# A change to a kernel

A Trainium2 kernel in raw Bass. Each change is traced through the code before it is run; then its result is given, and at the end why.

## The inputs

From the reference program:

~~~python
D_MODEL = 1024
BATCH = 1
SEQ = 256
DEPTH = 2
DEC_BATCH = 1
DEC_SEQ = 1024
PAST_LEN = 256
GRID_W = 64
N_EVEN = (DEPTH + 1) // 2
N_ODD = DEPTH // 2
A_WIDTH = D_MODEL // 2
A_GROUPS = 4
A_GROUP_DIM = A_WIDTH // A_GROUPS
CHUNK = 128
B_HEADS = 4
B_DK = (D_MODEL // 2) // B_HEADS
B_DV = (D_MODEL // 2) // B_HEADS
RET_CHUNK = 128
ROPE_BASE = 10000.0
ROPE_PAIRS_AXIS = B_DK // 4
POOL_WINDOWS = (2, 4, 8, 16)
POOL_GROUPS = len(POOL_WINDOWS)
POOL_DIM = D_MODEL // POOL_GROUPS
D_FF = 4 * D_MODEL
EPS = 1e-6
QK_W = B_HEADS * B_DK
V_W = B_HEADS * B_DV
IN_SPLITS = (A_WIDTH, 2 * A_WIDTH, 2 * A_WIDTH + QK_W, 2 * A_WIDTH + 2 * QK_W,
             2 * A_WIDTH + 2 * QK_W + V_W, 2 * A_WIDTH + 2 * QK_W + 2 * V_W)
IN_WIDTH = 2 * A_WIDTH + 2 * QK_W + 3 * V_W
OUT_WIDTH = A_WIDTH + V_W
kernel_name = "hybrid_gmlp_retention_pool_diffusion_step"
_drawn_inputs = setup_inputs
def setup_inputs(seed: int = 0) -> dict:
    key = jax.random.key(seed)
    ks = jax.random.split(key, 24)
    f32 = jnp.float32
    nrm = lambda k, shape, s: jax.random.normal(k, shape, f32) * s
    gammas = 1.0 - 2.0 ** (-5.0 - jnp.arange(B_HEADS, dtype=f32))
    decay_base = jnp.log(-jnp.log(gammas))
    return {
        "x_prompt": nrm(ks[0], (BATCH, SEQ, D_MODEL), 1.0),
        "x_sample": nrm(ks[1], (DEC_BATCH, DEC_SEQ, D_MODEL), 1.0),
        "state_ret": nrm(ks[2], (DEC_BATCH, N_EVEN, 2, B_HEADS, B_DK, B_DV), 0.5),
        "c": nrm(ks[3], (DEC_BATCH, D_MODEL), 1.0),
        "c_ctx": nrm(ks[4], (D_MODEL,), 1.0),
        "ada_w": nrm(ks[5], (DEPTH, D_MODEL, 6 * D_MODEL), 0.5 * D_MODEL ** -0.5),
        "ada_b": nrm(ks[6], (DEPTH, 6 * D_MODEL), 0.01),
        "norm_mix": 1.0 + nrm(ks[7], (DEPTH, D_MODEL), 0.05),
        "norm_mlp": 1.0 + nrm(ks[8], (DEPTH, D_MODEL), 0.05),
        "mlp_w1": nrm(ks[9], (DEPTH, D_MODEL, D_FF), D_MODEL ** -0.5),
        "mlp_w2": nrm(ks[10], (DEPTH, D_FF, D_MODEL), D_FF ** -0.5),
        "ev_w_in": nrm(ks[11], (N_EVEN, D_MODEL, IN_WIDTH), D_MODEL ** -0.5),
        "ev_w_s": nrm(ks[12], (N_EVEN, A_GROUPS, CHUNK, CHUNK), CHUNK ** -0.5),
        "ev_b_s": 1.0 + nrm(ks[13], (N_EVEN, A_GROUPS, CHUNK), 0.1),
        "ev_vnorm": 1.0 + nrm(ks[14], (N_EVEN, A_GROUPS, A_GROUP_DIM), 0.05),
        "ev_decay": decay_base[None, None, :] + nrm(ks[15], (N_EVEN, 2, B_HEADS), 0.1),
        "ev_w_out": nrm(ks[16], (N_EVEN, OUT_WIDTH, D_MODEL), OUT_WIDTH ** -0.5),
        "od_w_pool": nrm(ks[17], (N_ODD, POOL_GROUPS, POOL_DIM, POOL_DIM), POOL_DIM ** -0.5),
        "od_pool_scale": 1.0 + nrm(ks[18], (N_ODD, D_MODEL), 0.1),
        "final_norm": 1.0 + nrm(ks[19], (D_MODEL,), 0.05),
    }
def setup_inputs(seed=0):
    import zlib
    import numpy as np
    out = dict(_drawn_inputs(seed))
    spreads = {}
    factors = {'ev_b_s': 3.946,
     'ev_vnorm': 7.988,
     'state_ret': 2.749,
     'norm_mlp': 2.959,
     'od_pool_scale': 3.259}
    for name, (base, spread) in spreads.items():
        noise = np.random.default_rng([zlib.crc32(name.encode()), seed]).standard_normal(out[name].shape)
        drawn = base * np.exp(spread * noise) if base else spread * noise
        out[name] = __import__('jax').numpy.asarray(drawn.astype(out[name].dtype))
    for name, factor in factors.items():
        out[name] = (out[name] * factor).astype(out[name].dtype)
    return out
~~~

## The kernel

This version passes the check below. Parts that the changes do not touch are left out, as marked.

~~~python
import numpy as np
import concourse.bass as bass
from concourse import mybir
F32 = mybir.dt.float32
F32R = mybir.dt.float32r
ALU = mybir.AluOpType
ACT = mybir.ActivationFunctionType
P = 128
D = 1024
DT = D // P
SAMPLE, PROMPT = 1024, 256
T = SAMPLE + PROMPT
# ... lines 13 to 20 left out
NMOD = 6 * DT
# ... lines 22 to 25 left out
TB = [(0, 512, 1), (512, 512, 1), (1024, 256, 0)]
NTB = len(TB)
GRP = NTB * DT
# ... lines 29 to 35 left out
U_OUT = N_IN
N_OUT = D // UC
U_MLP = [U_OUT + N_OUT, U_OUT + N_OUT + 2 * NCH + 1]
U_ONE = U_MLP[1]
U_POOL = U_MLP[1] - 1
IN_GROUPS = [NT if tok else NTB * HT for _, _, _, tok in IN_UNITS]
IN_CUM = [sum(IN_GROUPS[:i]) for i in range(N_IN + 1)]
ADA_BATCH = NMOD // NCH
ADA_IN_UNITS = {0: 0, 3: 1, 4: 2, 5: 3, 6: 4, 7: 5, 8: 6, 9: 7}
ADA_IN = ADA_BATCH * len(ADA_IN_UNITS)
ADA_L0 = NMOD - 2 * DT
ADA_OUT_TILES = [range(n, min(n + ADA_BATCH, ADA_L0)) for n in range(ADA_IN, ADA_L0, ADA_BATCH)]
ADA_OPS = 2 * DT
ADA_OUT_AT = {1: (0, 0), 2: (0, 1), 3: (0, 2), 4: (0, 3), 7: (1, 0), 8: (1, 1), 9: (1, 2), 10: (1, 3),
# ... lines 50 to 80 left out
HD = DT // 2
# ... lines 82 to 88 left out
FAST_BANK = [(2, 3, 6, 1, 4, 5, 2, 3)[d] if p == "prompt" else (6, 1)[d % 2] if p in (2, 3, 5) else 2 + d for p, d in FAST_SEQ]
FAST_TILE = [(2, d) if p == "prompt" else (GOES_TO[p][1], HD * GOES_TO[p][0] + d) for p, d in FAST_SEQ]
# ... lines 91 to 95 left out
def products(l, ch):
    if not isinstance(ch, int):
        return FAST_GRP * ch + (GRP - FAST_GRP) if len(FAST[l]) else GRP * ch
    return GRP * ch + (FAST_GRP - GRP) * sum(1 for c in FAST[l] if c < ch)
def halves(l, ch):
    if not isinstance(ch, int):
        return FAST_MID * ch + (PAIRS - FAST_MID) if len(FAST[l]) else PAIRS * ch
    return PAIRS * ch + (FAST_MID - PAIRS) * sum(1 for c in FAST[l] if c < ch)
# ... lines 104 to 111 left out
    return sum(1 for a in ADVANCE if a < s)
# ... lines 113 to 132 left out
SAME_TILE = {"1": ("2", 1), "2": ("1", 0), "pa": ("pa", 1), "pb": ("pb", 1), "6": ("3", 1), "5": ("7", 1), "7": ("5", 0),
# ... lines 134 to 154 left out
def after(eng, sem, n):
    if isinstance(n, int) and n <= 0:
        return
    eng.wait_ge(sem, n)
def build(nc, ctx, x_prompt, x_sample, state_ret, c, c_ctx, ada_w, ada_b, norm_mix, norm_mlp, mlp_w1, mlp_w2,
# ... lines 160 to 168 left out
    X = at("X", A_X, [P, DT, T])
# ... lines 170 to 180 left out
    rows = at("rows", A_R1 + 8, [P, P])
    ada_rows = at("ada_rows", A_R1 + 8.5, [P, P])
    mod_rows = at("mod_rows", A_E, [2, 2 * DT * P])
# ... lines 184 to 230 left out
    csm = small("csm", [P, P + 2 + 64])
    ident = csm[:, 0:P]
    edges = csm[:, P + 2:P + 66].rearrange("p (g s e) -> p g s e", g=4, s=2)
    vec = small("vec", [P, 68])
    adab = small("adab", [P, 2 * NMOD])
    sc2 = small("sc2", [P, DT, 2])
    mod = small("mod", [P, 2, NMOD, 2])
# ... lines 238 to 240 left out
    dec = small("dec", [P, 8])
    ned = small("ned", [P, 8])
    kd = small("kd", [P, 8])
    cd = small("cd", [P, 8])
# ... lines 245 to 280 left out
    bank = [pair[i // 2][:, 512 * (i % 2):512 * (i % 2 + 1)] for i in range(8)]
    ADA_BANK, WS_BANK = bank[7], bank[6]
# ... lines 283 to 293 left out
    wpool_v = od_w_pool[0].rearrange("g (k p) d -> p (g k) d", p=P)
    x_in = [x_sample[0, 0:512].rearrange("(n p) d -> p n d", p=P),
            x_sample[0, 512:1024].rearrange("(n p) d -> p n d", p=P),
            x_prompt[0].rearrange("(n p) d -> p n d", p=P)]
# ... lines 298 to 306 stand in the diff
    w_raw, w_hi, w_lo, a_raw, a_acc, a_mm = sem("w_raw"), sem("w_hi"), sem("w_lo"), sem("a_raw"), sem("a_acc"), sem("a_mm")
    sq_ok, sum_add, sum_mm, rms_ok, rstd_ok = sem("sq_ok"), sem("sum_add"), sem("sum_mm"), sem("rms_ok"), sem("rstd_ok")
    xn_ok, hs_ok, h_hi, h_lo = sem("xn_ok"), sem("hs_ok"), sem("h_hi"), sem("h_lo")
    in_mm, in_ev, ws_in, ws_mm, ws_ev = sem("in_mm"), sem("in_ev"), sem("ws_in"), sem("ws_mm"), sem("ws_ev")
    v_bn, v_stat, v_sd, v_rstd, v_norm = sem("v_bn"), sem("v_stat"), sem("v_sd"), sem("v_rstd"), sem("v_norm")
    sp_mm, t_ok, a_ok, a_hi, a_lo, a_spilled = (sem("sp_mm"), sem("t_ok"), sem("a_ok"), sem("a_hi"), sem("a_lo"),
                                                sem("a_spilled", 2))
    rope_in, swap_in, rot_s, rot_c, rot_ok, gate_out = (sem("rope_in"), sem("swap_in", 2), sem("rot_s"), sem("rot_c"),
                                                        sem("rot_ok"), sem("gate_out"))
    pos_in, tab_exp, tab_ok, state_in, zero_ok = sem("pos_in"), sem("tab_exp"), sem("tab_ok"), sem("state_in"), sem("zero_ok")
    s_out, s_back = sem("s_out", 2), sem("s_back", 2)
    kt_mm, kx_ok, kv_mm, s_ok, new_out = sem("kt_mm"), sem("kx_ok"), sem("kv_mm"), sem("s_ok"), sem("new_out")
    sc_mm, pt_ok, qd_ok, y_mm, y_bn, y_stat = sem("sc_mm"), sem("pt_ok"), sem("qd_ok"), sem("y_mm"), sem("y_bn"), sem("y_stat")
    y_sd, y_rstd, y_nmr, yn_ok, gate_in = sem("y_sd"), sem("y_rstd"), sem("y_nmr"), sem("yn_ok"), sem("gate_in", 2)
    gm_f, gm_b, b_ok, bt_mm, b_hi, b_lo = sem("gm_f"), sem("gm_b"), sem("b_ok"), sem("bt_mm"), sem("b_hi"), sem("b_lo")
    x_back, a_back, out_mm, out_ev = sem("x_back", NTB), sem("a_back"), sem("out_mm"), sem("out_ev")
    band_step, band_ok, band_mm, t_sd, t_rs, t_hi, t_lo = sem("band_step"), sem("band_ok"), sem("band_mm"), sem("t_sd"), sem("t_rs"), sem("t_hi"), sem("t_lo")
    c_mm, p_full, p_hi, p_lo = sem("c_mm"), sem("p_full"), sem("p_hi"), sem("p_lo")
    pool_mm, pool_ev = sem("pool_mm"), sem("pool_ev")
    m1_mm, relu_ok, sqr_ok, mid_hi, mid_lo = (sem("m1_mm", 1), sem("relu_ok", 1), sem("sqr_ok", 1), sem("mid_hi", 1),
                                              sem("mid_lo", 1))
    m2_mm, m2_ev = sem("m2_mm", 2), sem("m2_ev", 2)
    s_add, s_hi, s_lo, t_full = sem("s_add", 1), sem("s_hi", 1), sem("s_lo", 1), sem("t_full", 1)
    yt_mm, yt_sum, yt_sd, yt_rstd, yt_ok, y_done = (sem("yt_mm"), sem("yt_sum"), sem("yt_sd"), sem("yt_rstd"), sem("yt_ok"),
                                                    sem("y_done"))
    fin_in = sem("fin_in")
    x_kept, x_again, g_add, g_full, g_hi, g_lo = (sem("x_kept"), sem("x_again"), sem("g_add"), sem("g_full"), sem("g_hi"),
                                                  sem("g_lo"))
    m_mm, m_act, m_dve = sem("m_mm"), sem("m_act"), sem("m_dve")
    q_add, q_hi, q_lo = sem("q_add"), sem("q_hi"), sem("q_lo")
    f_hi, f_lo, w2_raw = g_hi, g_lo, s_out
    mid_out, mid_in = ada0_in, x_loaded + x_back + a_spilled
# ... lines 339 to 341 left out
        return mid_out[Q[name]], OUT_BASE[Q[name]] + 16 * n
    def in_done(name, n):
        return mid_in[Q[name]], IN_BASE[Q[name]] + 16 * n
    n_mm, n_sq, n_sd, n_rs, n_row, n_xg = sem("n_mm"), sem("n_sq"), sem("n_sd"), sem("n_rs"), sem("n_row"), sem("n_xg")
# ... lines 346 to 351 stand in the diff
        else:
            terms = ((w_hi_ap, m_hi_ap), (w_hi_ap, m_lo_ap), (w_lo_ap, m_hi_ap))
        for n, (a, b) in enumerate(terms):
            mm = nc.tensor.matmul(out, a, b, start=first and n == 0, stop=last and n == 2, skip_group_check=chained)
# ... lines 356 to 374 left out
    def h_part(q, part, d, tb):
        if q == 3:
            return (h1H, h1L)[part][tb][:, d, :]
        return (hH, hL)[part][:, d, cols(tb)]
    MID_PART = {"B11": (0, 0), "B21": (1, 0), "T1": (0, 1), "B22": (1, 1), "T2": (0, 0), "T3": (1, 0), "p0": (0, 2), "p1": (1, 2)}
    def hidden(name):
        if name == "T4":
            return ts4H[:, :], ts4L[:, :], r_b[0][:, :]
        k, tb = MID_PART[name]
        return tuple(m[:, k, cols(tb)] for m in (midH, midL, midF))
# ... lines 385 to 411 left out
    def slot_free(U):
# ... lines 413 to 422 left out
        return (pool_mm, GRP)
    block = ctx.enter_context(nc.Block())
    @block.sync
    def _(sp):
# ... lines 427 to 445 left out
                raw(U, w1_v[l][:, :, bass.ds(ch * UC, UC)])
        def ada_load(batch, pr, l, col, tiles=ADA_BATCH):
            after(sp, a_acc, ADA_OPS * batch)
            sp.dma_start(ada_st[pr][:, :, 0:tiles * P], ada_v[l][:, :, bass.ds(col, tiles * P)]).then_inc(a_raw, 16)
# ... lines 450 to 462 stand in the diff
            if v + 2 <= U_OUT:
                raw_static(v + 2)
            if v in ADA_IN_UNITS:
                b = ADA_IN_UNITS[v]
                ada_load(b, 0, 0, (2 * DT + ADA_BATCH * b) * P)
            if v == 0:
                sp.wait_ge(h_lo, GRP)
# ... lines 470 to 472 left out
            if is_u:
                for tb in range(NTB):
                    for f in range(HT):
# ... lines 476 to 478 left out
                        sp.dma_start(a_dram[0][:, g, cols(tb)], gaH[i % 2][:, 0:w].bitcast(F32)).then_inc(a_spilled[i % 2], 16)
                        sp.wait_ge(a_lo, i + 1)
                        sp.dma_start(a_dram[1][:, g, cols(tb)], gaL[i % 2][:, 0:w].bitcast(F32)).then_inc(a_spilled[i % 2], 16)
# ... lines 482 to 527 left out
        for k in range(2, NT):
# ... lines 529 to 532 left out
            if k in (6, 7):
# ... lines 534 to 536 left out
                sp.dma_start(X[:, ds, cols(0)], x_dram[:, ds, cols(0)]).then_inc(x_back[0], 16)
        for tb in (1, 2):
            sp.wait_ge(sc_mm, min(4 * (tb + 1), NT))
            sp.wait_ge(qd_ok, 2 * min(4 * (tb + 1), NT))
            sp.dma_start(X[:, :, cols(tb)], x_dram[:, :, cols(tb)]).then_inc(x_back[tb], 16)
# ... lines 542 to 600 left out
        sp.wait_ge(pool_ev, GRP)
        for i in range(2):
            sp.dma_start(x_dram[:, HD * i:HD * (i + 1), :], X[:, HD * i:HD * (i + 1), :]).then_inc(x_kept, 16)
# ... lines 604 to 619 left out
        for i, p in enumerate(("5", "6", "7")):
# ... lines 621 to 625 left out
            sp.dma_start(X[:, ds, :], x_dram[:, ds, :]).then_inc(x_again, 16)
# ... lines 627 to 657 left out
    def _(act):
        def split_hi(U, free, slot):
            act.wait_ge(w_raw, 16 * (U + 1))
            act.wait_ge(*free)
            nc.scalar.activation(ringH[slot][:, :], stage[:, :], ACT.Copy).then_inc(w_hi, 1)
        def split_static(U):
            split_hi(U, slot_free(U), U % 2)
# ... lines 665 to 671 stand in the diff
                after(act, sum_add, ADDS[(t, d)] - 1)
                dst = sq_b[ADDS[(t, d)] % 2][:, 0:w]
            nc.scalar.activation(dst, X[:, d, cols(t)], ACT.Square).then_inc(sq_ok, 1)
        def rms(tb):
            act.wait_ge(sum_mm, tb + 1)
            nc.scalar.activation(acc[:, cols(tb)], TOTAL_BANK[tb][:, 0:TB[tb][1]], ACT.Sqrt, bias=eps_t[:, :],
                                 scale=1.0 / D).then_inc(rms_ok, 1)
        def split_hi_half(U, half):
# ... lines 680 to 682 left out
            e = nc.scalar.activation(ringH[U % 2][:, hs], stage[:, hs], ACT.Copy)
            if half == 1:
                e.then_inc(w_hi, 1)
        def apply_hi(tb):
            act.wait_ge(gain_ok, 1)
            for d in range(DT):
                if tb == 1 and d in (3, 5):
                    split_hi_half(1, (d - 3) // 2)
# ... lines 691 to 697 stand in the diff
                (64, ev_vnorm[0])]
        for r, v in vecs:
# ... lines 700 to 717 stand in the diff
        rms(2)
        for b in range(4):
            act.wait_ge(ada0_mm, 2 * (b + 1))
            nc.scalar.activation(mod_rows[0:2, 512 * b:512 * (b + 1)], bank[b][0:2, :], ACT.Copy).then_inc(row_ok, 1)
            if b == 1:
                act.wait_ge(w_raw, 16)
                nc.scalar.activation(ringH[0][:, :], stage[:, :], ACT.Copy).then_inc(w_hi, 1)
        def swap_halves(hd):
            after(act, rot_ok, hd - 1)
            unit = [(k, h) for k, h, _, _ in IN_UNITS].index(("qk"[hd // HEADS], hd % HEADS // HT))
# ... lines 728 to 731 left out
        for ui, (kind, half, _, tok) in enumerate(IN_UNITS):
            for g in range(IN_GROUPS[ui]):
                if ui == 0 and g == 0:
                    apply_hi(0)
# ... lines 736 to 741 stand in the diff
                        for h in range(HEADS):
                            e = nc.scalar.activation(tab[:, a, h, :], tab[:, a, h, :], ACT.Exp,
                                                     scale=ned[:, 4 * (a % 2) + h:4 * (a % 2) + h + 1])
                    e.then_inc(tab_exp, 1)
                act.wait_ge(in_mm, G + 1)
                if tok:
                    src = bank[G if ui == 0 and g < 8 else G % 4][:, 0:UC]
# ... lines 749 to 751 left out
                    elif kind == "val":
# ... lines 753 to 755 left out
                        ev = nc.scalar.activation(val[:, g, lo:hi], src, ACT.Copy)
                    else:
# ... lines 758 to 760 left out
                        ev = nc.scalar.activation(gate_st[:, g, :], src, ACT.Silu)
                else:
# ... lines 763 to 771 left out
                    else:
# ... lines 773 to 775 left out
                        ev = nc.scalar.activation(qk[:, hd, cols(tb)], src, ACT.Copy,
                                                  scale=float(P) ** -0.5 if kind == "k" else 1.0)
# ... lines 778 to 781 left out
                if ui == 2 and g == 3:
# ... lines 783 to 788 left out
                if g == 0 and ui > 0:
                    split_static(ui + 1)
# ... lines 791 to 796 left out
        for k in range(NT + 3):
            m = k - 3
            if 0 <= m < NT:
                act.wait_ge(bt_mm, m + 1)
                nc.scalar.activation(hH[:, HEADS:DT, m * P:(m + 1) * P],
                                     bank[6 + m % 2][:, :].rearrange("p (h i) -> p h i", h=HEADS), ACT.Copy).then_inc(b_hi, 1)
# ... lines 803 to 824 left out
        def tile_sd(q, nth):
            c, j0, j1 = STAT[q], FIRST_TILE[nth], FIRST_TILE[nth + 1]
            act.wait_ge(n_sq, NT * NTH[q] + j1)
            nc.scalar.activation(ysum[:, j0:j1, c + 1], ysum[:, j0:j1, c], ACT.Sqrt, bias=eps_t[:, :], scale=1.0 / D).then_inc(n_sd, 1)
        def norm_hi(q, nth, d):
            tb, i = END_BLOCKS[nth], DT * nth + d
            act.wait_ge(n_xg, GRP * MLP_NTH[q] + i + 1)
            nc.scalar.activation(h_part(q, 0, d, tb), XG[q][i % 2][:, 0:TB[tb][1]], ACT.Identity,
                                 bias=shift(q, d, TB[tb][2])).then_inc(h_hi, 1)
        def pool_sd(j):
            c = STAT[2]
            act.wait_ge(n_sq, NT + j + 1)
            nc.scalar.activation(ysum[:, j, c + 1:c + 2], ysum[:, j, c:c + 1], ACT.Sqrt, bias=eps_t[:, :], scale=1.0 / D).then_inc(t_sd, 1)
        def pool_tile_hi(j):
            c = STAT[2]
            act.wait_ge(t_rs, j + 1)
            nc.scalar.activation(tH[END_TILES[j]][:, :], tile_pair(2, j)[:, :], ACT.Copy, scale=ysum[:, j, c + 2:c + 3]).then_inc(t_hi, 1)
        def pooled_hi(n):
            nth, g = UNITS[n]
            w, cond = TB[END_BLOCKS[nth]][1:]
            for f in range(HT):
# ... lines 846 to 852 left out
                nc.scalar.activation(pH[:, n % 2, f, 0:w], pF[:, f, 0:w], ACT.Copy).then_inc(p_hi, 1)
# ... lines 854 to 903 left out
        def mlp_fast(l, ch):
# ... lines 905 to 913 left out
            def high(name, src=None):
                hi, _, full = hidden(name)
                nc.scalar.activation(hi, full if src is None else src, ACT.Copy).then_inc(mid_hi[l], 1)
            split_hi(U + 1, (m2_mm[l], products(l, ch)), (U_MLP[l] + 1) % 2)
            act.wait_ge(s_add[l], 4 * ch)
            nc.scalar.activation(sumH[:, :, :], sumF[:, :, :], ACT.Copy).then_inc(s_hi[l], 1)
# ... lines 920 to 1129 left out
    def _(pool):
# ... lines 1131 to 1160 left out
        for ui, (kind, half, _, tok) in enumerate(IN_UNITS):
# ... lines 1162 to 1189 left out
        for k in range(NT + 2):
            if k < NT:
                after(pool, y_mm, 2 * (k - 1))
                for d in range(2):
                    nc.gpsimd.tensor_tensor(qd[k % 2][:, d, :, :], qk[:, 0:HEADS, k * P:(k + 1) * P], tab[:, 2 + d, :, :],
                                            ALU.mult).then_inc(qd_ok, 1)
            n = k - 2
            if n >= 0:
# ... lines 1198 to 1200 left out
                nc.gpsimd.tensor_tensor(y1, y1, gt[n % 2][:, 1, :, :].rearrange("p a n -> p (a n)"), ALU.mult).then_inc(gm_b, 1)
# ... lines 1202 to 1208 left out
        def band_tables():
            pool.wait_ge(h_lo, GRP * 2)
# ... lines 1211 to 1220 left out
            for i, c0 in enumerate((PADW, P)):
                nc.gpsimd.tensor_tensor(bandE[i][:, :, :], bandT[:, :, c0:c0 + PADW], edges[:, :, i, :], ALU.mult).then_inc(band_step, 1)
            pool.wait_ge(band_step, 15)
            nc.gpsimd.tensor_tensor(bandM[:, :, PADW:PADW + P], bandT[:, :, PADW:PADW + P],
                                    ident.unsqueeze(1).to_broadcast([P, 4, P]), ALU.subtract).then_inc(band_step, 1)
            for i, c0 in enumerate((0, P - PADW)):
                nc.gpsimd.tensor_tensor(bandE[i][:, :, :], bandE[i][:, :, :],
                                        ident[:, c0:c0 + PADW].unsqueeze(1).to_broadcast([P, 4, PADW]), ALU.subtract).then_inc(band_step, 1)
# ... lines 1229 to 1274 left out
        def quarter_add(full, tb, d, k):
            pool.wait_ge(h_lo, GRP * 2 + DT * (1 + tb) + d + 1)
# ... lines 1277 to 1345 left out
        pool.wait_ge(pool_ev, GRP)
# ... lines 1347 to 1375 left out
    def _(dve):
        V = nc.vector
        def rstd(tb):
            dve.wait_ge(rms_ok, tb + 1)
            V.reciprocal(acc[:, cols(tb)], acc[:, cols(tb)]).then_inc(rstd_ok, 1)
        def gains(q):
            l, m = q // 2, q % 2
            v0 = (32 if m else 16) + DT * l
            V.scalar_tensor_tensor(out=gain[q][:, :, :], in0=mod[:, l, 3 * DT * m + DT:3 * DT * m + 2 * DT, :], scalar=1.0,
                                   in1=vec[:, v0:v0 + DT].unsqueeze(2).to_broadcast([P, DT, 2]),
                                   op0=ALU.add, op1=ALU.mult).then_inc(gain_ok, 1)
        def mods(l, j0, j1, col, nth, copies=2):
            V.tensor_tensor(mod[:, l, j0:j1, :],
                            ADA_BANK[:, col:col + 2 * copies * (j1 - j0)].rearrange("p (j c r) -> p j c r", c=2, r=copies)[:, :, :, 0],
                            adab[:, NMOD * l + j0:NMOD * l + j1].unsqueeze(2).to_broadcast([P, j1 - j0, 2]),
                            ALU.add).then_inc(mod_ok, 1)
            dve.wait_ge(mod_ok, nth)
        def apply(tb):
            w, cond = TB[tb][1:]
            def modulated(d):
                i = DT * tb + d
                dve.wait_ge(*xn_done(tb, d))
                after(dve, h_lo, i - 1)
                V.tensor_scalar(hs_b[i % 2][:, 0:w], xnT[:, d, cols(tb)], gain[0][:, d, cond:cond + 1], shift(0, d, cond),
                                ALU.mult, ALU.add).then_inc(hs_ok, 1)
            def lower(d):
                i = DT * tb + d
                dve.wait_ge(h_hi, i + 1)
                dve.wait_ge(hs_ok, i + 1)
                V.tensor_tensor(hL[:, d, cols(tb)], hs_b[i % 2][:, 0:w], hH[:, d, cols(tb)].bitcast(F32),
                                ALU.subtract).then_inc(h_lo, 1)
            for d in range(DT):
                modulated(d)
                if d > 0:
                    lower(d - 1)
            lower(DT - 1)
        def ada_part(batch, pr, part, parts, tiles=ADA_BATCH):
# ... lines 1413 to 1416 left out
            for i in range(per * part, per * (part + 1)):
# ... lines 1418 to 1420 left out
                if k == 0:
                    V.tensor_scalar(acc, src, sc2[:, k, cond:cond + 1], None, ALU.mult).then_inc(a_acc, 1)
                else:
                    dve.wait_ge(a_acc, ADA_OPS * batch + i - 1)
                    V.scalar_tensor_tensor(out=acc, in0=src, scalar=sc2[:, k, cond:cond + 1], in1=acc,
                                           op0=ALU.mult, op1=ALU.add).then_inc(a_acc, 1)
        def update(mm, n, ev, src, gate_ap, t, d, own=None):
            dve.wait_ge(mm, n)
            if own is not None:
                after(dve, *own)
# ... lines 1431 to 1457 stand in the diff
        ada_batch(0)
        for n in range(NT):
            dve.wait_ge(in_ev, IN_CUM[1] + n + 1)
            for g in range(4):
# ... lines 1462 to 1470 left out
        for n in range(NT):
            for g in range(4):
                a, j = vtok[:, n, g * P:(g + 1) * P], 4 * n + g
                e = V.tensor_scalar(a, a, vmv[:, j, 0:1], vmv[:, j, 1:2], ALU.subtract, ALU.mult)
# ... lines 1475 to 1478 left out
        for half in range(HT):
            ui = 3 + half
            b = ADA_IN_UNITS[ui]
            for g6 in range(NTB * HT):
# ... lines 1483 to 1487 left out
                V.scalar_tensor_tensor(out=ga[i % 2][:, 0:w].rearrange("p (c i) -> p c i", **chunks),
                                       in0=bank[4 + i % 2][:, 0:w].rearrange("p (c i) -> p c i", **chunks),
                                       scalar=vec[:, 64 + g:65 + g],
                                       in1=bias_b[:, g, :].unsqueeze(1).to_broadcast([P, w // P, P]),
                                       op0=ALU.mult, op1=ALU.add).then_inc(t_ok, 1)
                dve.wait_ge(t_ok, i + 1)
                dve.wait_ge(in_ev, IN_CUM[ui] + g6 + 1)
                V.tensor_tensor(ga[i % 2][:, 0:w], ga[i % 2][:, 0:w], ug[i % 2][:, 0:w], ALU.mult).then_inc(a_ok, 1)
# ... lines 1496 to 1498 left out
        for hd in range(2 * HEADS):
            dve.wait_ge(swap_in[hd % 2], 32 * (hd // 2 + 1))
            V.tensor_tensor(swap[hd % 2][:, :], swap[hd % 2][:, :], rope[:, 1, :], ALU.mult).then_inc(rot_s, 1)
            dve.wait_ge(rot_s, hd + 1)
            dve.wait_ge(rot_c, hd + 1)
            V.tensor_tensor(qk[:, hd, 0:SAMPLE], qk[:, hd, 0:SAMPLE], swap[hd % 2][:, :], ALU.add).then_inc(rot_ok, 1)
            if hd % 2 == 1:
                ada_batch(3 + hd // 2)
        ada_batch(BATCHES_IN - 1)
# ... lines 1508 to 1514 stand in the diff
                dve.wait_ge(kt_mm, 2 * j + d + 1)
                after(dve, kv_mm, 2 * (j - 2) + d + 1)
                V.tensor_tensor(kx[j % 2][:, d, :, :], bank[4 + d][:, :].rearrange("p (h e) -> p h e", h=HEADS),
                                kd[:, 4 * d:4 * d + 4].unsqueeze(2).to_broadcast([P, HEADS, P]), ALU.mult).then_inc(kx_ok, 1)
            for d in range(2):
# ... lines 1520 to 1525 left out
                for h in range(HEADS):
                    e = V.scalar_tensor_tensor(out=dst[:, h, :], in0=src[:, h, :], scalar=cd[:, 4 * d + h:4 * d + h + 1],
                                               in1=bank[6 + d][:, h * P:(h + 1) * P], op0=ALU.mult, op1=ALU.add)
# ... lines 1529 to 1531 left out
        for k in range(NT + 3):
            if k < NT:
                dve.wait_ge(sc_mm, k + 1)
                after(dve, y_mm, 2 * (k - 1))
                for d in range(2):
                    V.tensor_tensor(pt[k % 2][:, d, :, :], bank[k % 2][:, :].rearrange("p (h i) -> p h i", h=HEADS),
                                    tab[:, d, :, :], ALU.mult).then_inc(pt_ok, 1)
            m = k - 2
            if 0 <= m < NT:
# ... lines 1541 to 1543 left out
                V.tensor_tensor(y0, y0, gt[m % 2][:, 0, :, :].rearrange("p a n -> p (a n)"), ALU.mult).then_inc(gm_f, 1)
# ... lines 1545 to 1561 left out
            if 0 <= n < NT:
# ... lines 1563 to 1565 left out
                V.scalar_tensor_tensor(out=rnm[n % 2][:, :], in0=rmv[n % 2][:, :, 0], scalar=-1.0, in1=rmv[n % 2][:, :, 1],
                                       op0=ALU.mult, op1=ALU.mult).then_inc(y_nmr, 1)
# ... lines 1568 to 1572 left out
        def norm_scaled(q, nth, d):
# ... lines 1574 to 1576 left out
            after(dve, h_lo, GRP * TURN[q] + i - 1 if i > 1 else 0)
            V.scalar_tensor_tensor(out=XG[q][i % 2][:, 0:w], in0=X[:, d, cols(tb)], scalar=gain[q][:, d, cond:cond + 1],
                                   in1=ROW_BANK[:, 0:w], op0=ALU.mult, op1=ALU.mult).then_inc(n_xg, 1)
        def norm_lower(q, nth, d):
            tb, i = END_BLOCKS[nth], DT * nth + d
            dve.wait_ge(h_hi, GRP * TURN[q] + i + 1)
# ... lines 1583 to 1595 left out
        def pool_tile_lo(j):
            c, n = STAT[2], END_TILES[j]
            dve.wait_ge(t_hi, j + 1)
            V.scalar_tensor_tensor(out=tL[n][:, :], in0=tile_pair(2, j)[:, :], scalar=ysum[:, j, c + 2:c + 3],
                                   in1=tH[n][:, :].bitcast(F32), op0=ALU.mult, op1=ALU.subtract).then_inc(t_lo, 1)
# ... lines 1601 to 1638 left out
        def finish(j):
# ... lines 1640 to 1645 left out
            V.scalar_tensor_tensor(out=ytok[n][:, :], in0=pair[END_PAIR[j]][:, :], scalar=ysum[:, j, 2:3], in1=fin[:, :],
                                   op0=ALU.mult, op1=ALU.mult).then_inc(yt_ok, 1)
        def pool_mods():
# ... lines 1649 to 1651 left out
            V.tensor_tensor(gpool[:, :, :], mod[:, 1, 2 * DT:3 * DT, :], vec[:, 56:56 + DT].unsqueeze(2).to_broadcast([P, DT, 2]),
                            ALU.mult).then_inc(gain_ok, 1)
# ... lines 1654 to 1660 left out
        def mlp(l, ch, first=False, last=False):
            n0 = NTB * HT * ch
            def hidden_lo(g):
                dve.wait_ge(mid_hi[l], halves(l, ch) + g + 1)
                tb = blocks[g // HT]
                V.tensor_tensor(midL[:, g % HT, cols(tb)], r_b[g % 3][:, 0:TB[tb][1]],
                                midH[:, g % HT, cols(tb)].bitcast(F32), ALU.subtract).then_inc(mid_lo[l], 1)
            blocks = END_BLOCKS if first or last else range(NTB)
            for g in range(NTB * HT):
                dve.wait_ge(relu_ok[l], n0 + g + 1)
                r = r_b[g % 3][:, 0:TB[blocks[g // HT]][1]]
                V.tensor_tensor(r, r, r, ALU.mult).then_inc(sqr_ok[l], 1)
# ... lines 1673 to 1693 left out
        def mlp_fast(l, ch):
            n0, h0, p0 = PAIRS * ch, halves(l, ch), products(l, ch)
            def square(g):
                dve.wait_ge(relu_ok[l], n0 + g + 1)
                V.tensor_tensor(r_b[g][:, :], r_b[g][:, :], r_b[g][:, :], ALU.mult).then_inc(sqr_ok[l], 1)
            def lower(name, src=None):
                hi, lo, full = hidden(name)
                dve.wait_ge(mid_hi[l], h0 + LO_ORDER.index(name) + 1)
                V.tensor_tensor(lo, full if src is None else src, hi.bitcast(F32), ALU.subtract).then_inc(mid_lo[l], 1)
            def evict(n):
                t, d = FAST_TILE[n]
                own = earlier(FAST_TILE, n)
# ... lines 1706 to 1747 left out
        dve.wait_ge(m2_ev[0], GRP)
# ... lines 1749 to 1815 left out
        def first_pass(s, c):
            ch = 2 * s + c
            m0, a0, d0 = first_mm(ch), first_act(ch), first_dve(ch)
            def total(name, buf, src, p, copy):
                dve.wait_ge(m_mm, m0 + M_AT[p])
                dve.wait_ge(m_act, a0 + A_AT[copy])
                V.tensor_tensor(buf[:, :], buf[:, :], src[:, :], ALU.add).then_inc(m_dve, 1)
            def relu_squared(name, buf):
# ... lines 1824 to 1826 left out
                V.scalar_tensor_tensor(out=out1[name][:, :], in0=buf[:, :], scalar=0.0, in1=buf[:, :], op0=ALU.max,
                                       op1=ALU.mult).then_inc(m_dve, 1)
# ... lines 1829 to 1841 left out
        def mid_low(s, name, n=None):
            dve.wait_ge(f_hi, F_PASS + 8 * s + (PIECES.index(name) if n is None else n) + 1)
            V.tensor_tensor(fL[name][:, :, :], fF[name][:, :, :], fH[name][:, :, :].bitcast(F32), ALU.subtract).then_inc(f_lo, 1)
        def second_pass(s, plain=False):
            for p in SEQ2:
                t, d0 = SECOND_TO[p]
                own, back = SAME_TILE[p]
                for d in range(HD):
                    if isinstance(s, int) and s == 0 and own != p and back == 1 or isinstance(s, int) and s == 0 and own == p:
                        dve.wait_ge(x_again, 16 * 3)
                        before = None
                    else:
                        before = (m2_ev[1], at2(s - back, own, d))
# ... lines 1855 to 1893 left out
    def _(pe):
        def ada_total(batch, tiles, pr, col):
            pe.wait_ge(a_acc, ADA_OPS * (batch + 1))
            for j in range(tiles):
                for i in range(2):
                    mm = nc.tensor.matmul(ADA_BANK[:, col(4 * j + 2 * i)], ada_acc[pr][:, j, i, :], ones[:, 0:2], start=True,
                                          stop=True)
            mm.then_inc(a_mm, 1)
# ... lines 1902 to 1934 stand in the diff
        def state_keys(st):
            j = ADVANCE.index(st)
            for d in range(2):
                n = RSTEPS[st][d]
# ... lines 1939 to 1941 left out
                for h in range(HEADS):
                    mm = nc.tensor.transpose(bank[4 + d][:, h * P:(h + 1) * P], qk[:, HEADS + h, n * P:(n + 1) * P], ident)
                mm.then_inc(kt_mm, 1)
        def state_values(st):
            j = ADVANCE.index(st)
# ... lines 1947 to 1958 left out
        for ui, (kind, half, _, tok) in enumerate(IN_UNITS):
            pe.wait_ge(w_lo, ui + 1)
            wH, wL = (r[ui % 2][:, :].rearrange("p (k n) -> p k n", k=DT) for r in (ringH, ringL))
            if ui == 0:
# ... lines 1963 to 1974 left out
            for g in range(IN_GROUPS[ui] if ui > 0 else 0):
                tb = (0 if g < 4 else 1 if g < 8 else 2) if tok else g // HT
                after(pe, in_ev, G - 3)
                for k in range(DT):
# ... lines 1979 to 1982 left out
                    else:
                        fs = slice((g % HT) * P, (g % HT + 1) * P)
                        mm = pair_pass(bank[G % 4][:, 0:TB[tb][1]], wH[:, k, fs], wL[:, k, fs], hH[:, k, cols(tb)],
                                       hL[:, k, cols(tb)], k == 0, k == DT - 1)
# ... lines 1987 to 2117 left out
        def mlp(l, ch, first=False, last=False):
# ... lines 2119 to 2124 left out
            for nth, tb in enumerate(blocks):
                for f in range(HT):
# ... lines 2127 to 2132 left out
                    for k in range(DT):
                        if first and f == 0:
                            pe.wait_ge(h_lo, GRP * (l + 1) + DT * nth + k + 1)
# ... lines 2136 to 2169 left out
        def mlp_fast(l, ch):
# ... lines 2171 to 2178 left out
            def second_product(n):
                p, d = FAST_SEQ[n]
                w_name, m_name = FACTORS[p]
                own = earlier(FAST_BANK, n)
                pe.wait_ge(m2_ev[l], p0 + own + 1)
                pe.wait_ge(mid_lo[l], h0 + LO_ORDER.index(m_name) + 1)
# ... lines 2185 to 2187 left out
            def prompt_product(n):
                d = FAST_SEQ[n][1]
                own = earlier(FAST_BANK, n)
# ... lines 2191 to 2410 left out
def constants():
# ... lines 2412 to 2420 left out
    rows, cs = np.meshgrid(j, j, indexing="ij")
# ... lines 2422 to 2447 left out
~~~

## The check

Each version is built for the chip and then run in the instruction-level simulator with its race detector on. The run must end, and the outputs must be finite and agree with the reference within bounds. A version can fail by a data race, a semaphore race, a deadlock, NaN or inf, wrong values, a read of memory that it has not written, or a refusal by the build. The simulator fills memory that was never written with NaN and refuses most reads of bytes that still belong to an earlier tile.

## Change 1, to the kernel above

~~~diff
--- before.py
+++ after.py
@@ -298,9 +298,10 @@
     y_out = [y_sample[0, n * P:(n + 1) * P, :] for n in range(NS)] + [y_prompt[0, n * P:(n + 1) * P, :] for n in range(2)]
     def sem(name, n=None):
         return nc.alloc_semaphore(name) if n is None else [nc.alloc_semaphore(f"{name}{i}") for i in range(n)]
-    const_in, x_loaded, ada0_in = sem("const_in"), sem("x_loaded", NTB), sem("ada0_in", 8)
+    xt_act = sem("xt_act")
+    csm_in, const_in, x_loaded, ada0_in = sem("csm_in"), sem("const_in"), sem("x_loaded", NTB), sem("ada0_in", 8)
     fill_ok, vec_mm, vec_ev, silu_ok = sem("fill_ok"), sem("vec_mm"), sem("vec_ev"), sem("silu_ok")
-    dec_exp, dec_neg, dec_tab = sem("dec_exp"), sem("dec_neg"), sem("dec_tab")
+    dec_tab = sem("dec_tab")
     xt_mm, xt_ev, x_spilled, ada0_mm, mod_ok, gain_ok = (sem("xt_mm"), sem("xt_ev"), sem("x_spilled"), sem("ada0_mm"),
                                                          sem("mod_ok"), sem("gain_ok"))
     xn_v, row_ok, row_mm = sem("xn_v"), sem("row_ok"), sem("row_mm")
@@ -346,6 +347,8 @@
     def cols(tb):
         t0, w, _ = TB[tb]
         return slice(t0, t0 + w)
+    def x_block_in(i):
+        return (xt_act, i // 3 + 1) if i % 3 == 1 else (xt_ev, i + 1 - (i + 1) // 3)
     def pair_pass(out, w_hi_ap, w_lo_ap, m_hi_ap, m_lo_ap, first, last, weights_moving=False, chained=False):
         if weights_moving:
             terms = ((m_hi_ap, w_hi_ap), (m_hi_ap, w_lo_ap), (m_lo_ap, w_hi_ap))
@@ -450,13 +453,12 @@
         for tb in range(NTB):
             n0, n1 = TB[tb][0] // P, (TB[tb][0] + TB[tb][1]) // P
             sp.dma_start(xtok[:, n0:n1, :], x_in[tb]).then_inc(x_loaded[tb], 16)
-            if tb == 0:
-                sp.wait_ge(const_in, 16 * 10)
         for i in range(8):
             sp.dma_start(ada0[i][:, :, :], ada_v[0][:, :, i * UC:(i + 1) * UC]).then_inc(ada0_in[i], 16)
         raw_static(0)
         raw_static(1)
-        sp.wait_ge(xt_ev, GRP)
+        sp.wait_ge(xt_ev, GRP - GRP // 3)
+        sp.wait_ge(xt_act, GRP // 3)
         sp.dma_start(x_dram, X[:, :, :]).then_inc(x_spilled, 16)
         for v in range(N_IN):
             is_u = IN_UNITS[v][0] == "u"
@@ -665,7 +667,10 @@
         def square(i):
             t, d = BY_BLOCK[i]
             w = TB[t][1]
-            act.wait_ge(xt_ev, i + 1)
+            if i % 3 == 1:
+                act.wait_ge(xt_mm, i + 1)
+                nc.scalar.activation(X[:, d, cols(t)], bank[i % 4][:, 0:w], ACT.Copy).then_inc(xt_act, 1)
+            act.wait_ge(*x_block_in(i))
             if d == 0:
                 dst = acc[:, cols(t)]
             else:
@@ -691,7 +696,7 @@
                 i = DT * tb + d
                 act.wait_ge(hs_ok, i + 1)
                 nc.scalar.activation(hH[:, d, cols(tb)], hs_b[i % 2][:, 0:TB[tb][1]], ACT.Copy).then_inc(h_hi, 1)
-        act.dma_start(csm[:, :], small_const).then_inc(const_in, 16)
+        act.dma_start(csm[:, :], small_const).then_inc(csm_in, 16)
         vecs = [(0, c_ctx.rearrange("(k p) -> k p", p=P)), (8, c[0].rearrange("(k p) -> k p", p=P)),
                 (16, norm_mix.rearrange("l (k p) -> (l k) p", p=P)), (32, norm_mlp.rearrange("l (k p) -> (l k) p", p=P)),
                 (48, final_norm.rearrange("(k p) -> k p", p=P)), (56, od_pool_scale[0].rearrange("(k p) -> k p", p=P)),
@@ -700,18 +705,25 @@
             act.dma_start(rows[r:r + v.shape[0], :], v).then_inc(const_in, 16)
         act.dma_start(ada_rows[0:2 * NMOD, :], ada_b.rearrange("l (k p) -> (l k) p", p=P)).then_inc(const_in, 16)
         act.dma_start(dec[:, :], ev_decay.rearrange("o a h -> o (a h)").to_broadcast([P, 8])).then_inc(const_in, 16)
-        act.wait_ge(const_in, 16 * 10)
-        nc.scalar.activation(dec[:, :], dec[:, :], ACT.Exp).then_inc(dec_exp, 1)
-        act.wait_ge(dec_neg, 1)
-        nc.scalar.activation(kd[:, 0:4], ned[:, 0:4], ACT.Exp, scale=csm[:, P:P + 1]).then_inc(dec_tab, 1)
-        nc.scalar.activation(kd[:, 4:8], ned[:, 4:8], ACT.Exp, scale=csm[:, P + 1:P + 2]).then_inc(dec_tab, 1)
-        nc.scalar.activation(cd[:, :], ned[:, :], ACT.Exp, scale=float(P)).then_inc(dec_tab, 1)
-        act.wait_ge(vec_ev, 1)
-        nc.scalar.activation(sc2[:, :, :].rearrange("p k c -> p c k"), vec[:, 0:16].rearrange("p (c k) -> p c k", c=2),
-                             ACT.Silu).then_inc(silu_ok, 1)
+        def decay_tables():
+            act.wait_ge(csm_in, 16)
+            act.wait_ge(const_in, 16 * 9)
+            nc.scalar.activation(dec[:, :], dec[:, :], ACT.Exp).then_inc(dec_tab, 1)
+            act.wait_ge(dec_tab, 1)
+            nc.scalar.activation(ned[:, :], dec[:, :], ACT.Copy, scale=-1.0).then_inc(dec_tab, 1)
+            act.wait_ge(dec_tab, 2)
+            nc.scalar.activation(kd[:, 0:4], ned[:, 0:4], ACT.Exp, scale=csm[:, P:P + 1]).then_inc(dec_tab, 1)
+            nc.scalar.activation(kd[:, 4:8], ned[:, 4:8], ACT.Exp, scale=csm[:, P + 1:P + 2]).then_inc(dec_tab, 1)
+            nc.scalar.activation(cd[:, :], ned[:, :], ACT.Exp, scale=float(P)).then_inc(dec_tab, 1)
+        def silu():
+            act.wait_ge(vec_ev, 1)
+            nc.scalar.activation(sc2[:, :, :].rearrange("p k c -> p c k"), vec[:, 0:16].rearrange("p (c k) -> p c k", c=2),
+                                 ACT.Silu).then_inc(silu_ok, 1)
         act.wait_ge(fill_ok, 2)
         for i in range(GRP):
             square(i)
+            if i == HD:
+                silu()
             if i == 2 * DT - 1:
                 rms(0)
         rms(1)
@@ -736,6 +748,8 @@
                     apply_hi(1)
                 if ui == 0 and g == 2:
                     apply_hi(2)
+                if ui == 5 and g == 0:
+                    decay_tables()
                 if ui == 10 and g == 1:
                     act.wait_ge(pos_in, 16)
                     for a in range(4):
@@ -1431,27 +1445,32 @@
             V.scalar_tensor_tensor(out=X[:, d, cols(t)], in0=src[:, 0:TB[t][1]], scalar=gate_ap, in1=X[:, d, cols(t)],
                                    op0=ALU.mult, op1=ALU.add).then_inc(ev, 1)
         dve.wait_ge(fill_ok, 2)
-        dve.wait_ge(dec_exp, 1)
-        V.tensor_scalar(ned[:, :], dec[:, :], -1.0, None, ALU.mult).then_inc(dec_neg, 1)
-        dve.wait_ge(vec_mm, 1)
-        V.tensor_copy(vec[:, :], bank[5][:, 0:68]).then_inc(vec_ev, 1)
-        dve.wait_ge(vec_mm, 2)
-        V.tensor_copy(adab[:, :], bank[4][:, 0:2 * NMOD]).then_inc(vec_ev, 1)
         for i, (t, d) in enumerate(BY_BLOCK):
             dve.wait_ge(xt_mm, i + 1)
-            V.tensor_copy(X[:, d, cols(t)], bank[i % 4][:, 0:TB[t][1]]).then_inc(xt_ev, 1)
-        for tb in range(NTB):
-            rstd(tb)
+            if i % 3 != 1:
+                V.tensor_copy(X[:, d, cols(t)], bank[i % 4][:, 0:TB[t][1]]).then_inc(xt_ev, 1)
+            if i == DT - 1:
+                dve.wait_ge(vec_mm, 1)
+                V.tensor_copy(vec[:, :], bank[5][:, 0:68]).then_inc(vec_ev, 1)
+                dve.wait_ge(vec_mm, 2)
+                V.tensor_copy(adab[:, :], bank[4][:, 0:2 * NMOD]).then_inc(vec_ev, 1)
+        def normal_half(tb):
             dve.wait_ge(rstd_ok, tb + 1)
             for d in range(1, DT, 2):
                 V.tensor_tensor(xnT[:, d, cols(tb)], X[:, d, cols(tb)], acc[:, cols(tb)], ALU.mult).then_inc(xn_v, 1)
-        dve.wait_ge(row_mm, 1)
+        for tb in range(2):
+            rstd(tb)
+            normal_half(tb)
+        rstd(2)
+        dve.wait_ge(row_mm, 4)
         dve.wait_ge(vec_ev, 2)
         mods(0, 0, 2 * DT, 0, 1, 1)
         gains(0)
         dve.wait_ge(gain_ok, 1)
-        for tb in range(NTB):
-            apply(tb)
+        apply(0)
+        normal_half(2)
+        apply(1)
+        apply(2)
         def ada_batch(b):
             ada_part(b, 0, 0, 1)
         dve.wait_ge(silu_ok, 1)
@@ -1508,7 +1527,7 @@
         dve.wait_ge(a_mm, BATCHES_IN)
         mods(0, 2 * DT, 5 * DT, ADA_COL0, 2)
         gains(1)
-        dve.wait_ge(dec_tab, 3)
+        dve.wait_ge(dec_tab, 5)
         dve.wait_ge(state_in, 32)
         for j, st in enumerate(ADVANCE):
             for d in range(2):
@@ -1902,33 +1921,43 @@
         def total(tb):
             pe.wait_ge(sum_add, ADDS[(tb, DT - 1)] + 1)
             nc.tensor.matmul(TOTAL_BANK[tb][:, 0:TB[tb][1]], ones[:, :], acc[:, cols(tb)], start=True, stop=True).then_inc(sum_mm, 1)
-        pe.wait_ge(const_in, 16 * 10)
-        nc.tensor.transpose(bank[5][:, 0:68], rows[0:68, :], ident[0:68, 0:68]).then_inc(vec_mm, 1)
-        nc.tensor.transpose(bank[4][:, 0:2 * NMOD], ada_rows[0:2 * NMOD, :], ident[0:2 * NMOD, 0:2 * NMOD]).then_inc(vec_mm, 1)
+        pe.wait_ge(csm_in, 16)
         pe.wait_ge(fill_ok, 2)
         for tb in range(NTB):
             pe.wait_ge(x_loaded[tb], 16)
             n0 = TB[tb][0] // P
             for d in range(DT):
                 i = DT * tb + d
-                after(pe, xt_ev, i - 3)
+                if i > 3:
+                    pe.wait_ge(*x_block_in(i - 4))
                 for n in range(TB[tb][1] // P):
                     mm = nc.tensor.transpose(bank[i % 4][:, n * P:(n + 1) * P], xtok[:, n0 + n, d * P:(d + 1) * P], ident)
                 mm.then_inc(xt_mm, 1)
+            if tb == 0:
+                pe.wait_ge(const_in, 16 * 9)
+                nc.tensor.transpose(bank[5][:, 0:68], rows[0:68, :], ident[0:68, 0:68]).then_inc(vec_mm, 1)
+                nc.tensor.transpose(bank[4][:, 0:2 * NMOD], ada_rows[0:2 * NMOD, :],
+                                    ident[0:2 * NMOD, 0:2 * NMOD]).then_inc(vec_mm, 1)
+        def mod_columns(b):
+            pe.wait_ge(row_ok, b + 1)
+            for j in range(4 * b, 4 * b + 4):
+                mm = nc.tensor.transpose(ADA_BANK[:, 2 * j:2 * j + 2], mod_rows[0:2, j * P:(j + 1) * P], ident[0:2, 0:2])
+            mm.then_inc(row_mm, 1)
         pe.wait_ge(silu_ok, 1)
-        pe.wait_ge(xt_ev, GRP)
+        pe.wait_ge(xt_ev, GRP - GRP // 3)
+        pe.wait_ge(xt_act, GRP // 3)
         for i in range(8):
             pe.wait_ge(ada0_in[i], 16)
             for k in range(DT):
                 mm = nc.tensor.matmul(bank[i // 2][0:2, UC * (i % 2):UC * (i % 2 + 1)], sc2[:, k, :], ada0[i][:, k, :],
                                       start=(k == 0), stop=(k == DT - 1))
             mm.then_inc(ada0_mm, 1)
-            if i in (0, 3, 5):
-                total((0, 3, 5).index(i))
-        for j in range(2 * DT):
-            after(pe, row_ok, j // 4 + 1)
-            mm = nc.tensor.transpose(ADA_BANK[:, 2 * j:2 * j + 2], mod_rows[0:2, j * P:(j + 1) * P], ident[0:2, 0:2])
-        mm.then_inc(row_mm, 1)
+            if i in (0, 2, 4):
+                total((0, 2, 4).index(i))
+            if i in (5, 6):
+                mod_columns(i - 5)
+        mod_columns(2)
+        mod_columns(3)
         def ada_in_total(b):
             c0 = ADA_COL0 + 4 * ADA_BATCH * b
             ada_total(b, ADA_BATCH, 0, lambda i: slice(c0 + i, c0 + i + 2))
~~~

### Trace

1. The diff, hunk by hunk.
   - Semaphores: adds `xt_act` and `csm_in`, drops `dec_exp` and `dec_neg`. The net count is unchanged.
   - Helper `x_block_in(i)`: maps a block index to a wait on `xt_act` or `xt_ev`.
   - SP: drops its `const_in` wait; the spill now waits on `xt_ev` 16 and `xt_act` 8.
   - ACT `square`: copies block i from `bank[i % 4]` to `X` when `i % 3 == 1`.
   - ACT constants: `csm` gets its own semaphore, the decay work becomes `decay_tables()`, and `silu()` moves behind `square(HD)`.
   - ACT unit loop: `decay_tables()` at `ui == 5`, `g == 0`.
   - DVE: skips a third of the X copies, moves the `vec`/`adab` copies, and reorders `normal_half`, `rstd` and `apply`.
   - DVE: `dec_tab` wait goes from 3 to 5.
   - PE: waits `csm_in`, then per-block waits; the vec transposes follow block 0. Totals go at i = 0, 2, 4, and `mod_columns` is split into four.

2. Counts of `x_block_in`. `GRP` is 3*8 = 24. The ACT blocks are 1, 4, 7, ..., 22, eight of them, and `GRP // 3` is 8. DVE has 16.
   - Block 0 gives `xt_ev` 1, block 2 gives 3 - 1 = 2, block 3 gives 3, block 5 gives 6 - 2 = 4, and block 23 gives 24 - 8 = 16.
   - Block 1 gives `xt_act` 1, block 16 gives 6, and block 22 gives 8.
   - Each value equals the number of copies by that engine up to that block. The counts hold.

3. Constants. `vecs` has seven entries, at rows 0, 8, 16, 32, 48, 56 and 64. With `ada_rows` and `dec` that makes nine increments of 16, so `const_in, 16 * 9` is the full total. `csm_in` has one DMA and waits for 16. The Trainium skill's DMA page says only the full count means that all data has landed, and both waits ask for the full count.

4. Does `silu()` after `square(4)` stall the front of the kernel?
   - By then ACT has copied blocks 1 and 4, so `xt_act` is 2.
   - PE at i = 5 needs block 1 (`xt_act` 1), at i = 6 block 2 (`xt_ev` 2), and at i = 7 block 3 (`xt_ev` 3). DVE supplies the latter two without ACT.
   - PE then transposes `rows` into `bank[5]`. DVE passes `xt_mm` 8 at i = 7, waits `vec_mm` 1 and copies.
   - `vec_ev` 1 releases ACT. This place does not hang.

5. The rest of the ACT loop: can ACT always reach its own copies? The lines are `for i in range(GRP): square(i)`, with `if i == 2 * DT - 1: rms(0)` inside the loop. 2 * 8 - 1 is 15, so `rms(0)` is issued after `square(15)` and ahead of `square(16)`.
   - `rms(0)` begins with `act.wait_ge(sum_mm, 1)`.
   - At that point ACT has made the copies for i = 1, 4, 7, 10 and 13, so `xt_act` is 5.
   - The copies for 16, 19 and 22 lie behind `rms(0)` on the ACT stream. The Trainium skill's PSUM page describes the ScalarE queue as strict FIFO, so they cannot pass it.

6. Who raises `sum_mm`? `total(tb)` does, through `nc.tensor.matmul(TOTAL_BANK[tb]...).then_inc(sum_mm, 1)`. Its only printed calls are inside the `for i in range(8)` matmul loop on PE, at i = 0, 2, 4. The PE region from line 1902 to 1934 is printed whole.
   - Before that loop PE must finish the transposes and pass `pe.wait_ge(xt_ev, GRP - GRP // 3)` and `pe.wait_ge(xt_act, GRP // 3)`, that is `xt_act` at 8.
   - It meets a block sooner, in the transposes. At tb = 2, d = 4, i = 20, and `pe.wait_ge(*x_block_in(16))` asks for `xt_act` 16 // 3 + 1 = 6.
   - `xt_act` stands at 5. The sixth increment is the copy in `square(16)`.

7. The cycle, written out: PE at i = 20 waits for `xt_act` 6; `square(16)` on ACT stands behind `rms(0)`; `rms(0)` waits for `sum_mm` 1; `total(0)` on PE stands behind the transpose at i = 20. Can another engine break it?
   - `xt_act` is incremented only in `square`.
   - `sum_mm` comes from a matmul, and PE is the engine that is stuck.
   - DVE stops as well. It can copy blocks up to 18, but its wait for `xt_mm` 21 at i = 20 fails.
   - SP blocks at the spill, since `xt_act` never reaches 8.
   - Before the change DVE made all 24 copies with no dependence on `rms(0)`, so PE could run on to `total(0)`. The new ACT copies close the loop, whatever the timing.

8. Could a different order of `BY_BLOCK` avoid it? Its definition is left out. The index i, and not (t, d), decides the `xt_act` copies, the waits and the place of `rms(0)`, so its order does not alter the cycle.

9. Remaining places, briefly.
   - Decay: `decay_tables()` raises `dec_tab` five times, and DVE waits for 5. ACT waits for 1 before it reads `dec` and for 2 before it reads `ned`. The `ned` read at `ui == 10` comes later on ACT.
   - Banks: the vec transposes use banks 4 and 5 while the X blocks use 0 to 3, so the vec transposes and the X blocks touch separate banks there.
   - `row_mm` is raised once by each of four `mod_columns` calls, and DVE waits for 4.
   - `normal_half(tb)` reads X after `rstd_ok`, whose chain goes through `rms_ok` and the ACT copies of that block.
   - None of these would be met before the cycle.

10. Weighing. The wait cycle between ACT's `rms(0)` and PE's transpose at i = 20 is certain on every schedule and comes before any output is written. Data produced up to that point is ordered by the waits traced above. The forecast is a deadlock: ACT waits on `sum_mm`, PE waits on `xt_act`, and neither is ever raised.

Verdict before the run: it deadlocks (chance of passing: 2 in 100).

### Result

The version deadlocked.

~~~text
DeadlockException: Deadlock detected!
simulate(): machine quiescent with 26 timeline(s) still parked — deadlock:
  core 0 I-1100: parked on SemWait { wait: SyncWait { sync_type: semaphore, id: 136, ant_name: Some("sum_mm"), wait_mode: sem_ge_imm, wait_value: Some(1), wait_reg: None }, receive_overhead_ns: 8 }
  core 0 I-277: parked on SemWait { wait: SyncWait { sync_type: semaphore, id: 130, ant_name: Some("w_lo"), wait_mode: sem_ge_imm, wait_value: Some(1), wait_reg: None }, receive_overhead_ns: 0 }
  core 0 I-2898: parked on SemWait { wait: SyncWait { sync_type: semaphore, id: 134, ant_name: Some("sq_ok"), wait_mode: sem_ge_imm, wait_value: Some(18), wait_reg: None }, receive_overhead_ns: 8 }
  core 0 I-3650: parked on SemWait { wait: SyncWait { sync_type: semaphore, id: 119, ant_name: Some("xt_mm"), wait_mode: sem_ge_imm, wait_value: Some(21), wait_reg: None }, receive_overhead_ns: 7 }
  core 0 I-6952: parked on SemWait { wait: SyncWait { sync_type: semaphore, id: 100, ant_name: Some("xt_act"), wait_mode: sem_ge_imm, wait_value: Some(6), wait_reg: None }, receive_overhead_ns: 29 }
[cut]
~~~

## Trying a fix

Steps 5 to 7 found this: the message's `sum_mm` 1 is ACT in `rms(0)`, and its `xt_act` 6 is PE before block 20. A repair must put every ACT copy ahead of `rms(0)`; moving that call behind the loop keeps the split copies.

~~~diff
--- before.py
+++ after.py
@@ -725,6 +725,5 @@
             if i == HD:
                 silu()
-            if i == 2 * DT - 1:
-                rms(0)
+        rms(0)
         rms(1)
         rms(2)
~~~

All eight ACT copies now precede `rms(0)`, so PE can finish its transposes and reach `total(0)`. The three totals at i = 0, 2, 4 precede `mod_columns(0)`, whose `row_ok` follows `rms(2)`. No count changes. The remaining risk is a left-out Pool line that needs `rstd_ok` before its last additions, or a fault in the moved constants that the deadlock hid; both look less likely than a pass. Chance of passing: 87 in 100.

The patched version passed the check.

The run confirms that the loop is gone and that no fault hidden behind it fails the check; it was not run on a chip. This is a cure, and all eight ACT copies stay. It gives up the place of `rms(0)` ahead of squares 16 to 23. The try's "must put every ACT copy ahead" is too strong: `total(0)` could likely go before PE's wait at i = 20, though `TOTAL_BANK` is left out.

## Why change 1 failed

The rule comes from the code: an in-order engine may wait for another's result only if that result needs nothing placed behind the wait. In the first kernel DVE made all 24 X copies, so PE could reach `total(0)` without any ACT work that stands behind `rms(0)`. A chip would hang too (not run): the Trainium skill's debugging page names unsatisfiable semaphore waits as a cause.

The trace in hindsight. The forecast was right, and steps 5 and 6 decided it.

Step 7 is likely false in "SP blocks at the spill": the message has an instruction parked on `w_lo` 1. PE's printed `w_lo` wait lies beyond its `xt_act` block, so the waiter is likely `raw_static(1)`, ahead of the spill; its body is left out. Step 10's "neither is ever raised" is false for `xt_act`, which reaches 5. Step 9's "None of these would be met before the cycle" is false for its banks item: PE issues the vec transposes after block 7, and DVE, parked at `xt_mm` 21, has already passed its `vec_mm` waits at i = 7.

The first result settles step 7's claim that DVE stops at `xt_mm` 21. Step 9's checks of `dec_tab` and `row_mm` lie past the deadlock, so only the patched version reached them, and it passed.

To carry over. When work moves to another engine's stream, list the waits that stand ahead of it there, and check that nothing needed to raise each awaited semaphore, on any engine, depends on work issued after that wait.
